# A change to a kernel

A Trainium2 kernel in raw Bass. Each change is traced through the code before it is run; then its result is given, and at the end why.

## The inputs

From the reference program:

~~~python
D_MODEL = 1024
BATCH = 1
SEQ = 1024
DEPTH = 1
CHUNK = 64
D_MIX = D_MODEL
D_CONV = D_MIX // 2
CONV_GROUPS = 8
CONV_WIDTH = 31
HEAD_DIM = 64
N_HEADS = (D_MIX - D_CONV) // HEAD_DIM
N_KV = 2
GROUP = N_HEADS // N_KV
WINDOW = 128
WINDOW_CHUNKS = WINDOW // CHUNK
IN_COLS = 2 * D_CONV + N_HEADS * HEAD_DIM + 2 * N_KV * HEAD_DIM
N_EXPERTS = 32
TOP_K = 4
D_FF = D_MODEL
SWIGLU_LIMIT = 7.0
SWIGLU_ALPHA = 1.702
EXPERT_BLOCK = 128
EPS = 1e-5
kernel_name = "hybrid_conformer_swa_sink_moe_block"
_drawn_inputs = setup_inputs
def setup_inputs(seed: int = 0) -> dict:
    key = jax.random.key(seed)
    ks = jax.random.split(key, 20)
    f32 = jnp.float32
    nrm = lambda k, shape, s: jax.random.normal(k, shape, f32) * s
    return {
        "x": nrm(ks[0], (BATCH, SEQ, D_MODEL), 1.0),
        "norm1_g": 1.0 + nrm(ks[1], (D_MODEL,), 0.02),
        "w_in": nrm(ks[2], (D_MODEL, IN_COLS), D_MODEL ** -0.5),
        "conv_w": nrm(ks[3], (CONV_WIDTH, D_CONV), CONV_WIDTH ** -0.5),
        "conv_b": nrm(ks[4], (D_CONV,), 0.02),
        "conv_ln_g": 1.0 + nrm(ks[5], (D_CONV,), 0.02),
        "conv_ln_b": nrm(ks[6], (D_CONV,), 0.02),
        "q_norm_g": 1.0 + nrm(ks[7], (HEAD_DIM,), 0.02),
        "k_norm_g": 1.0 + nrm(ks[8], (HEAD_DIM,), 0.02),
        "sinks": nrm(ks[9], (N_HEADS,), 1.0),
        "w_out": nrm(ks[10], (D_MIX, D_MODEL), D_MIX ** -0.5),
        "norm2_g": 1.0 + nrm(ks[11], (D_MODEL,), 0.02),
        "router_w": nrm(ks[12], (D_MODEL, N_EXPERTS), D_MODEL ** -0.5),
        "router_b": nrm(ks[13], (N_EXPERTS,), 0.01),
        "w1": nrm(ks[14], (N_EXPERTS, D_MODEL, 2 * D_FF), D_MODEL ** -0.5),
        "b1": nrm(ks[15], (N_EXPERTS, 2 * D_FF), 0.02),
        "w2": nrm(ks[16], (N_EXPERTS, D_FF, D_MODEL), D_FF ** -0.5),
        "b2": nrm(ks[17], (N_EXPERTS, D_MODEL), 0.02),
    }
def setup_inputs(seed=0):
    import zlib
    import numpy as np
    out = dict(_drawn_inputs(seed))
    spreads = {}
    factors = {'q_norm_g': 6.055, 'k_norm_g': 3.577, 'sinks': 4.121, 'b1': 5.498, 'b2': 6.289}
    for name, (base, spread) in spreads.items():
        noise = np.random.default_rng([zlib.crc32(name.encode()), seed]).standard_normal(out[name].shape)
        drawn = base * np.exp(spread * noise) if base else spread * noise
        out[name] = __import__('jax').numpy.asarray(drawn.astype(out[name].dtype))
    for name, factor in factors.items():
        out[name] = (out[name] * factor).astype(out[name].dtype)
    return out
~~~

## The kernel

This version passes the check below. Parts that the changes do not touch are left out, as marked.

~~~python
from contextlib import ExitStack
import numpy as np
import concourse.bass as bass
from concourse import mybir
P = 128
SEQ, D = 1024, 1024
NT = SEQ // P
KD = D // P
D_CONV, WIDTH = 512, 31
CT = D_CONV // P
PAD = WIDTH - 1
HD, NH, NKV = 64, 8, 2
GROUP = NH // NKV
QKV = NH * HD + 2 * NKV * HD
CHUNK = 64
WIN = 3 * CHUNK
NE, TOPK, FF = 32, 4, 1024
MT = FF // P
SLOTS = 256
WIDTHS = [128, 136, 144, 152, 176, 192, 256]
QG_ROWS = 32
QUADS = (SLOTS - P) // QG_ROWS
TQ = 64
QMAX = NE + SEQ * TOPK // SLOTS
QROW = D // 4 + NE
# ... lines 26 to 28 left out
HALF = 512
BANK_PAIRS = ((0, 2), (1, 3))
def hybrid_block(nc, x, norm1_g, w_in, conv_w, conv_b, conv_ln_g, conv_ln_b, q_norm_g, k_norm_g, sinks,
# ... lines 32 to 37 left out
    rows_d = nc.dram_tensor("token_rows", [SEQ, ROW], f32, kind="Internal").ap()
    quads_d = rows_d.rearrange("s (q c) -> (s q) c", q=4)
    out_q = out2.rearrange("s (q c) -> (s q) c", q=4)
    with ExitStack() as ctx:
        ctx.enter_context(nc.allow_non_contiguous_dma(reason="small constants"))
        def sb(name, shape, dt=f32):
            return ctx.enter_context(nc.sbuf_tensor(name, shape, dt))
        def sem(name):
            return ctx.enter_context(nc.semaphore(name))
        KW = 256
        arena = sb("arena", [P, 184 * KW + 192])
        def part(kib, *shape):
            at = int(kib * KW)
            n = int(np.prod(shape))
            flat = arena[:, at:at + n]
            if len(shape) == 1:
                return flat
            if len(shape) == 2:
                return flat.rearrange("p (a b) -> p a b", a=shape[0])
            return flat.rearrange("p (a b c) -> p a b c", a=shape[0], b=shape[1])
        w1_sb = part(0, KD, 2 * FF)
        w2_sb = part(64, MT, D)
        xT = part(96, KD, SLOTS)
        act = part(104, MT, SLOTS)
        g1 = part(120, 2, SLOTS)
        sg = part(122, 2, SLOTS)
        l1 = part(124, 2, SLOTS)
# ... lines 65 to 71 stand in the diff
        zeros = part(140, D)[0:2, :]
        onehot = part(152.5, 1024).bitcast(bf16).rearrange("p (t s) -> p t s", t=NT)
        qs = part(0, QKV - NKV * HD)
        sq = part(2.5, QKV - NKV * HD)
        qn = part(5, GROUP + 1, NKV, HD)
        qT = part(7.5, GROUP, P)
        S = part(9.5, NH, WIN)
        prob = part(15.5, NH, SLOTS)
# ... lines 80 to 82 left out
        sigb = part(56, 2, HALF)
        valb = part(60, 2, HALF)
        w_cv = part(64, KD, 2 * D_CONV)
        w_o = part(64, KD, D)
        uT = part(96, KD, SEQ)
        hb = part(96, 4, D)
        vrow = part(112, 2, ROW)
        zT = part(128, CT, PAD + SEQ)
        sqT = part(56, CT, HALF)
        xh = part(128, 2, D)
        vT = part(136, KD, P)
        sqx = part(24, D)
        hsq = part(121, D)
        cT = part(144.5, CT, SEQ)
        aT = part(160.5, CT, SEQ)
        xin = part(144.5, NT, D)
        kT = part(176.5, CHUNK + SEQ)
# ... lines 100 to 103 left out
        b2_rows = part(160, D)
        b2_q = part(164, D // 4)
        ident = sb("ident", [P, P])
        ones_f = sb("ones_f", [P, P])
        ones_ln = sb("ones_ln", [P, P])
        ones_b = sb("ones_b", [P, P], bf16)
        tri_b = sb("tri_b", [P, P], bf16)
        iota_s = sb("iota_s", [P, SLOTS], bf16)
        iota_e = sb("iota_e", [P, NE])
        tokcode = sb("tokcode", [P, NT, 2], bf16)
        tokid = sb("tokid", [P, NT])
# ... lines 115 to 133 left out
        ix8 = sb("ix8", [P, 8], u32)
        ixf = sb("ixf", [P, 8])
        mk = sb("mk", [P, 2, NE])
        eg = sb("eg", [P, NE])
        gg = sb("gg", [P, NE])
# ... lines 139 to 147 stand in the diff
        given = sb("given", [P, P])
        least = sb("least", [P, P])
        iota_c = sb("iota_c", [P, P])
        dead = sb("dead", [P, 1])
        wraps = sb("wraps", [P, 1])
        place = sb("place", [P, TQ])
        tc = sb("tc", [P, 9])
        diag = sb("diag", [P, 4 * TQ])
        tabI = sb("tabI", [P, 3 * TQ + 4], i32)
        baseB = sb("baseB", [P, 64])
        r8 = sb("r8", [P, NT])
# ... lines 159 to 166 left out
        idxq_pass = sb("idxq_pass", [P, QUADS], i32)
        idxq_cur = sb("idxq_cur", [P, QUADS], i32)
        gq_pass = sb("gq_pass", [P, QUADS])
        gq_cur = sb("gq_cur", [P, QUADS])
        idxf = sb("idxf", [P, 2])
        spots = sb("spots", [P, 2, 4])
        idx_q = sb("idx_q", [P, 8], i32)
        copies = sb("copies", [P, P])
        quad = sb("quad", [P, 4])
        quad_id = sb("quad_id", [P, 1])
# ... lines 177 to 182 left out
        bank = [ctx.enter_context(nc.psum_tensor(f"bank{b}", [P, HALF], f32)) for b in range(8)]
        x_in = [sem(f"x_in{t}") for t in range(NT)]
        wcv_in, wqkv_in, wo_in = [sem(f"wcv_in{i}") for i in range(2)], sem("wqkv_in"), sem("wo_in")
        first_tap, gate_mm, val_mm, rden_ready, s_clear = (
            sem(n) for n in ("first_tap", "gate_mm", "val_mm", "rden_ready", "s_clear"))
        rows_in, small_in = sem("rows_in"), sem("small_in")
        xh_in = [sem(f"xh_in{i}") for i in range(2)]
        b2_in, ident_ready, consts = sem("b2_in"), sem("ident_ready"), sem("consts")
        g1_in, g1_mm, g1_done = sem("g1_in"), sem("g1_mm"), sem("g1_done")
        cols_mm, cols_done, b1_mm, b1_done = sem("cols_mm"), sem("cols_done"), sem("b1_mm"), sem("b1_done")
        xsq, xss, xrs, u_ready = sem("xsq"), sem("xss"), sem("xrs"), sem("u_ready")
        ut_mm, ut_act, ut_dve = sem("ut_mm"), sem("ut_act"), sem("ut_dve")
        glu_mm, glu_ev, z_ready = sem("glu_mm"), sem("glu_ev"), sem("z_ready")
        q_mm, kv_mm, q_ev, kv_ev = sem("q_mm"), sem("kv_mm"), sem("q_ev"), sem("kv_ev")
        hss, hrs, qn_ready = sem("hss"), sem("hrs"), sem("qn_ready")
        qt_mm, qt_ev, s_mm, s_ev = sem("qt_mm"), sem("qt_ev"), sem("s_mm"), sem("s_ev")
        m_ready, e_ready, p_ready = sem("m_ready"), sem("e_ready"), sem("p_ready")
        pt_mm, pt_ev, o_mm, o_ev = sem("pt_mm"), sem("pt_ev"), sem("o_mm"), sem("o_ev")
        conv_done, mean_mm, cen_done, csq_done, var_mm = (sem(n) for n in (
            "conv_done", "mean_mm", "cen_done", "csq_done", "var_mm"))
        lvar, lrs, ln_mm, cn_done, mix_ready = (sem(n) for n in ("lvar", "lrs", "ln_mm", "cn_done", "mix_ready"))
        wo_mm, h_half, h_ready, h_sq, h_rs, v_ready = (sem(n) for n in (
            "wo_mm", "h_half", "h_ready", "h_sq", "h_rs", "v_ready"))
        vt_mm, vt_ev, lg_mm, lg_neg, eg_ready, gate_ready, mask_ready, lt_mm, lt_ev, fold_ready = (
            sem(n) for n in ("vt_mm", "vt_ev", "lg_mm", "lg_neg", "eg_ready", "gate_ready", "mask_ready", "lt_mm", "lt_ev",
                             "fold_ready"))
# ... lines 209 to 220 stand in the diff
        hid_mm, hid_free, g1_ready, sg_ready, sg_free, act_ready = (sem(n) for n in (
            "hid_mm", "hid_free", "g1_ready", "sg_ready", "sg_free", "act_ready"))
        yt_mm, yt_ev, yq_mm, yq_ev, yq_ready = (sem(n) for n in ("yt_mm", "yt_ev", "yq_mm", "yq_ev", "yq_ready"))
        added, quad_added, all_landed = sem("added"), sem("quad_added"), sem("all_landed")
        pool_past = sem("pool_past")
        dve_own, act_own, pool_own, dve_loop = sem("dve_own"), sem("act_own"), sem("pool_own"), sem("dve_loop")
# ... lines 227 to 232 left out
        def store_rows(sp, t):
            sp.wait_ge(h_ready, t + 1)
            sp.dma_start(out2[t * P:(t + 1) * P, :], hb[:, t % 4, :]).then_inc(h_out[t % 4], 16)
# ... lines 236 to 239 left out
        def load_w1(sp, c, e):
            src = expert(w1, e)
            for side in range(2):
                lo = side * FF + c * HALF
                sp.dma_start(w1_sb[:, :, lo:lo + HALF],
                             src[:, lo:lo + HALF].rearrange("(k p) n -> p k n", p=P)).then_inc(w1_in[c], 16)
        def load_w2(sp, c, e):
            src = expert(w2, e)
            sp.dma_start(w2_sb[:, :, c * HALF:(c + 1) * HALF],
                         src[:, c * HALF:(c + 1) * HALF].rearrange("(k p) n -> p k n", p=P)).then_inc(w2_in[c], 16)
        def load_b2(sp, e):
            src = b2[e:e + 1, :] if isinstance(e, int) else b2[ds(e, 1), :]
            sp.dma_start(b2_rows, src.to_broadcast([P, D])).then_inc(b2_in, 16)
            for j in range(4):
                sp.dma_start(b2_q[j * QG_ROWS:(j + 1) * QG_ROWS, :],
                             src[:, j * (D // 4):(j + 1) * (D // 4)].to_broadcast([QG_ROWS, D // 4])).then_inc(b2_in, 16)
        @block.sync
        def _(sp):
            def rows(v, n):
# ... lines 259 to 262 left out
            def load_cv(i, lo, n):
                for side in range(2):
                    at = side * D_CONV + lo
                    sp.dma_start(w_cv[:, :, at:at + n], w_in[:, at:at + n].rearrange("(k p) n -> p k n", p=P)
                                 ).then_inc(wcv_in[i], 16)
            as_rows = [(rows30[8:16, :], rows(norm2_g, 8)),
                       (rows30[16:20, :], rows(conv_b, 4)), (rows30[20:24, :], rows(conv_ln_g, 4)),
                       (rows30[24:28, :], rows(conv_ln_b, 4)),
                       (rows30[28:29, 0:HD], rows(q_norm_g, 1)), (rows30[28:29, HD:P], rows(q_norm_g, 1)),
                       (rows30[29:30, 0:HD], rows(k_norm_g, 1)), (rows30[29:30, HD:P], rows(k_norm_g, 1)),
                       (rows_cw[0:WIDTH, :], conv_w)]
            assert len(as_rows) == N_ROWS - 1
            small = [(rows_b1, b1.rearrange("e (m c) -> (e m) c", c=P).rearrange("(g r) c -> r g c", r=P)),
                     (rw[:], router_w.rearrange("(k p) e -> p k e", p=P)),
                     (sink[:], rows(sinks, 1).to_broadcast([P, NH])),
# ... lines 278 to 281 left out
            for dst, src in as_rows:
                sp.dma_start(dst, src).then_inc(rows_in, 16)
            load_x(range(4, NT))
            for dst, src in small:
                sp.dma_start(dst, src).then_inc(small_in, 16)
# ... lines 287 to 290 left out
            for g in range(NKV):
                lo = D_CONV + g * GROUP * HD
                sp.dma_start(w_o[g * HD:(g + 1) * HD, CT:KD, :],
                             w_out[lo:lo + GROUP * HD, :].rearrange("(j p) n -> p j n", p=HD)).then_inc(wo_in, 16)
            sp.wait_ge(conv_done, 2)
            sp.dma_start(g2_row, norm2_g.rearrange("(o n) -> o n", o=1).to_broadcast([P, D])).then_inc(g2_in, 16)
            for t in range(NT):
                if t >= 2:
                    sp.wait_ge(h_ready, t - 1)
# ... lines 300 to 313 left out
            for h in range(2):
                sp.wait_ge(gath_in[h], 16)
# ... lines 316 to 342 left out
        def gather_first(pool):
            pool.wait_ge(idx_ready, 1)
            pool.sem_inc(pool_past, 1)
            for h in range(2):
                pool.indirect_dma_start(out=gath[:, h, :], out_offset=None, in_=rows_d,
                                        in_offset=bass.IndirectOffsetOnAxis(ap=idx_next[:, h:h + 1], axis=0)
                                        ).then_inc(gath_in[h], 16)
# ... lines 350 to 363 left out
        def _(pool):
            own = [0]
            def link(ins):
                own[0] += 1
                ins.then_inc(pool_own, 1)
                pool.wait_ge(pool_own, own[0])
            def rsqrt_mean(dst, src, n, done):
                w = src.shape[-1]
                link(pool.tensor_scalar(src, src, 1.0 / n, EPS, ALU.mult, ALU.add))
                pool.tensor_tensor(dst, src, mhalf[:, 0:w], ALU.pow).then_inc(done, 1)
# ... lines 374 to 403 left out
            def glu(i):
                pool.wait_ge(glu_ev, 2 * (i + 1))
                c, h = divmod(i, 2)
                pool.tensor_tensor(zT[:, c, PAD + h * HALF:PAD + (h + 1) * HALF], sigb[:, i % 2, :],
                                   valb[:, i % 2, :], ALU.mult).then_inc(z_ready, 1)
# ... lines 409 to 426 left out
            for t in range(NT):
                pool.wait_ge(h_sq, t + 1)
# ... lines 429 to 432 left out
            for i in range(4):
                pool.wait_ge(h_out[i], 16 * (NT // 4))
# ... lines 435 to 442 left out
            def landed(pool, q):
                pool.wait_ge(added, q * 16 + 16)
                pool.wait_ge(quad_added, pool.snap(wide, min_val=0, max_val=QMAX) * (16 * QUADS) + 16)
# ... lines 446 to 463 left out
        def act_pass(a, q):
            q8 = a.snap(q * 8)
            q2 = a.snap(q * 2)
            for m in range(MT):
                a.wait_ge(g1_ready, q8 + m + 1)
                a.wait_ge(sg_free, q8 + m + 1)
                a.activation(sg[:, m % 2, :], g1[:, m % 2, :], ACT.Sigmoid, scale=ALPHA).then_inc(sg_ready, 1)
            def take_rows(b):
                a.wait_ge(yt_mm, q2 + b + 1)
# ... lines 473 to 475 left out
                lo = b * HALF
                a.activation(ytok[:, lo:lo + HALF], bank[4 + b][:], ACT.Copy, scale=gate_cur[:, 0:1]).then_inc(yt_ev, 1)
            def take_quads():
                a.wait_ge(yq_mm, q + 1)
                for g in range(QUADS):
                    src, at = quad_bank(g)
# ... lines 482 to 487 left out
        def _(a):
            own = [0]
            def link(ins):
                own[0] += 1
                ins.then_inc(act_own, 1)
                a.wait_ge(act_own, own[0])
# ... lines 494 to 517 left out
            def take_val(i, src):
                a.activation(valb[:, i % 2, :], src[:], ACT.Copy).then_inc(glu_ev, 1)
# ... lines 520 to 530 left out
            def take_q(s):
                a.wait_ge(q_mm, s + 1)
                a.activation(qs[:, 0:HALF], bank[4][:], ACT.Copy)
                a.activation(sq[:, 0:HALF], bank[4][:], ACT.Square).then_inc(q_ev, 1)
            def take_kv(s):
# ... lines 536 to 540 left out
                a.activation(vv[:, s, :], bank[5][:, P:2 * P], ACT.Copy).then_inc(kv_ev, 1)
# ... lines 542 to 546 left out
            def take_scores(s):
# ... lines 548 to 551 left out
                lo = CHUNK if s == 0 else 0
# ... lines 553 to 574 left out
            def take_PT(s):
                for g in range(NKV):
                    a.wait_ge(pt_mm, 3 * s + g + 1)
                    a.activation(PTc[:, g * GROUP:(g + 1) * GROUP, :],
                                 bank[g][:].rearrange("p (j q) -> p j q", j=GROUP), ACT.Copy).then_inc(pt_ev, 1)
# ... lines 580 to 586 left out
            def squares(h):
                if h == 1:
                    a.wait_ge(var_mm, 1)
                for c in range(CT):
                    a.wait_ge(cen_done, CT * h + c + 1)
                    a.activation(sqT[:, c, :], cT[:, c, h * HALF:(h + 1) * HALF], ACT.Square).then_inc(csq_done, 1)
# ... lines 593 to 632 left out
            def h_square(t):
                a.wait_ge(h_ready, t + 1)
                if t >= 1:
                    a.wait_ge(h_sq, t)
                a.activation(hsq, hb[:, t % 4, :], ACT.Square, accum_out=ss[:, 2, t:t + 1]
                             ).then_inc(h_sq, 1)
            def take_vT(t, sides=(0, 1)):
                if t >= 1:
                    a.wait_ge(lt_mm, t)
                for b in sides:
                    a.wait_ge(vt_mm, 2 * t + b + 1)
                    a.activation(vT[:, 4 * b:4 * b + 4, :], bank[4 + b][:].rearrange("p (k q) -> p k q", k=4),
                                 ACT.Copy).then_inc(vt_ev, 1)
            def take_lT(t):
                a.wait_ge(lt_mm, t + 1)
                a.activation(lgT[:], bank[6][:, 0:P], ACT.Copy).then_inc(lt_ev, 1)
# ... lines 649 to 662 left out
                    swish(1)
                if 1 <= t < NT - 1:
                    gate_exp(t - 1)
            take_vT(NT - 1, (0,))
            gate_exp(NT - 2)
# ... lines 668 to 687 stand in the diff
            with a.Fori(0, n_pass) as q:
                act_pass(a, q)
        OWN = 32
        FIRST_Q = SLOTS + 8
        def take_codes(v):
            return v.tensor_copy(idf[:], bank[2][:, SLOTS:SLOTS + 4])
        def take_idx(v, dst):
            codes = idf[:].rearrange("p (h c) -> p c h", c=2)
            return v.scalar_tensor_tensor(dst, codes[:, 0], float(P), codes[:, 1], ALU.mult, ALU.add)
        def dve_pass(v, q, e, e_next, prep, one_hots):
            q8 = v.snap(q * 8)
            q32 = v.snap(q * OWN)
            own = [0]
            def link(ins):
                own[0] += 1
                ins.then_inc(dve_loop, 1)
                v.wait_ge(dve_loop, q32 + own[0])
            link(v.tensor_copy(b1c[:], b1T[:, ds(e * (2 * MT), 2 * MT)]))
            def hidden_a(m):
                r = m % 2
                if m >= 2:
                    v.wait_ge(act_ready, q8 + (m - 1))
                v.wait_ge(hid_mm, q8 + m + 1)
                v.tensor_scalar(g1[:, r, :], bank[r][:, 0:SLOTS], b1c[:, m:m + 1], LIMIT, ALU.add, ALU.min
                                ).then_inc(g1_ready, 1)
                v.tensor_scalar(l1[:, r, :], bank[r][:, SLOTS:], b1c[:, MT + m:MT + m + 1], LIMIT + 1.0,
                                ALU.add, ALU.min).then_inc(hid_free, 1)
            def hidden_b(m):
                r = m % 2
                v.wait_ge(sg_ready, q8 + m + 1)
                own[0] += 1
                v.tensor_tensor(tt[:, r, :], g1[:, r, :], sg[:, r, :], ALU.mult).then_inc(dve_loop, 1)
                v.wait_ge(dve_loop, q32 + own[0])
                v.sem_inc(sg_free, 1)
                v.scalar_tensor_tensor(act[:, m, :], l1[:, r, :], 1.0 - LIMIT, tt[:, r, :], ALU.max, ALU.mult
                                       ).then_inc(act_ready, 1)
            link(prep(rank[:, :, ds(e_next, 1)].rearrange("p t o -> p (t o)"), baseB[:, ds(q + 1, 1)]))
            one_hots()
            hidden_a(0)
            for m in range(1, MT):
# ... lines 728 to 732 left out
                if m == 2:
# ... lines 734 to 736 left out
                    v.tensor_copy(idxq_pass[:], idx_q[:, QUADS:])
                    link(v.tensor_copy(idx_pass[:], idx_next[:]))
                    v.tensor_copy(idx_next[:], idxf[:]).then_inc(idx_ready, 1)
                    v.tensor_tensor(spots[:], idxf[:].unsqueeze(2).to_broadcast([P, 2, 4]),
                                    quad[:].unsqueeze(1).to_broadcast([P, 2, 4]), ALU.mult).then_inc(spots_ready, 1)
                if m == 3:
                    v.wait_ge(spread_mm, q + 2)
                    v.tensor_scalar(idx_q[:], bank[6][:, 16:24], 4.0, quad_id[:], ALU.mult, ALU.add
                                    ).then_inc(idx_q_ready, 1)
                if m == 4:
                    v.wait_ge(all_landed, q + 1)
                    v.tensor_copy(idx_cur[:], idx_pass[:, 0:1])
                    v.tensor_copy(idxq_cur[:], idxq_pass[:])
                    v.tensor_copy(gq_cur[:], gq_pass[:])
                    link(v.tensor_copy(gate_cur[:], gate_pass[:]))
# ... lines 752 to 757 stand in the diff
                    ins.then_inc(xt_ev, 1)
            next_gates = gath_q[:, :, ds(e_next + D // 4, 1)].rearrange("p g o -> p (g o)")
            v.tensor_copy(gq_pass[:], next_gates[:, QUADS:])
            link(v.tensor_tensor(gsel[:], next_gates[:, 0:QUADS], quad[:], ALU.mult))
            link(v.tensor_reduce(gate_pass[:], gsel[:], AX.X, ALU.add))
            v.sem_inc(dve_loop, OWN - own[0])
            v.wait_ge(b2_in, q * 80 + 80)
            def add_b2(b):
                v.wait_ge(yt_ev, q * 2 + b + 1)
                y = ytok[:, b * HALF:(b + 1) * HALF]
                return v.scalar_tensor_tensor(y, b2_rows[:, b * HALF:(b + 1) * HALF], gate_cur[:, 0:1], y, ALU.mult, ALU.add)
            add_b2(0)
            v.wait_ge(yq_ev, q + 2)
            for g in range(QUADS):
                last = v.scalar_tensor_tensor(ytq[:, g, :], b2_q, gq_cur[:, g:g + 1], ytq[:, g, :], ALU.mult, ALU.add)
# ... lines 773 to 775 left out
        def _(v):
            own = [0]
            def link(ins):
                own[0] += 1
                ins.then_inc(dve_own, 1)
                v.wait_ge(dve_own, own[0])
            v.wait_ge(g1_mm, 1)
            v.tensor_copy(cols[:, G1:G1 + KD], bank[7][:, 0:KD]).then_inc(g1_done, 1)
            def norm_x(t):
                v.wait_ge(xrs, t + 1)
                v.tensor_scalar(xin[:, t, :], xin[:, t, :], rs[:, 0, t:t + 1], None, ALU.mult).then_inc(u_ready, 1)
            def take_uT(g):
                h, k = divmod(g, KD)
                v.wait_ge(ut_mm, g + 1)
                v.tensor_scalar(uT[:, k, h * HALF:(h + 1) * HALF], turned_bank(g)[:], col(G1 + k), None, ALU.mult
# ... lines 791 to 797 left out
            link(v.tensor_reduce(fold[:], ident[:].rearrange("p (g e) -> p e g", g=4), AX.X, ALU.add))
            v.tensor_copy(copies[:].rearrange("p (q e) -> p q e", q=4), fold[:].unsqueeze(1).to_broadcast([P, 4, NE])
                          ).then_inc(fold_ready, 1)
            link(v.tensor_reduce(quad[:], ident[:].rearrange("p (g e) -> p g e", g=4), AX.X, ALU.add))
            link(v.scalar_tensor_tensor(quad_id[:], quad[:, 2:3], 2.0, quad[:, 1:2], ALU.mult, ALU.add))
            link(v.scalar_tensor_tensor(quad_id[:], quad[:, 3:4], 3.0, quad_id[:], ALU.mult, ALU.add))
# ... lines 804 to 807 left out
            v.tensor_copy(cols[:, CW:CW + CT * WIDTH], bank[3][:, CW:CW + CT * WIDTH]).then_inc(cols_done, 1)
            for g in range(KD + 1, 2 * KD, 2):
                take_uT(g)
            v.wait_ge(consts, 1)
            v.wait_ge(fold_ready, 1)
# ... lines 813 to 818 stand in the diff
                v.tensor_scalar(rw[:, k, :], rw[:, k, :], col(G2 + k), None, ALU.mult)
            v.wait_ge(b1_mm, 1)
            link(v.tensor_copy(b1T[:], bank[2][:]))
            b1v = b1T[:].rearrange("p (e s) -> p e s", e=NE)
            v.tensor_scalar_add(b1v[:, :, MT:], b1v[:, :, MT:], 1.0).then_inc(b1_done, 1)
# ... lines 824 to 830 left out
            def tap(c, lo, hi, j):
                v.wait_ge(first_tap, 2 * c + hi)
                lo, n = lo * HALF, (hi - lo) * HALF
                out_ = cT[:, c, lo:lo + n]
                link(v.scalar_tensor_tensor(out_, zT[:, c, lo + j:lo + j + n], col(CW + c * WIDTH + j), out_,
                                            ALU.mult, ALU.add))
# ... lines 837 to 843 left out
            def norm_qk(s, blocks):
# ... lines 845 to 852 left out
                v.tensor_tensor(qn[:, 0:GROUP], qs[:, 0:HALF].rearrange("p (g j d) -> p j g d", g=NKV, j=GROUP),
                                r[:, 0:NH].rearrange("p (g j) -> p j g", g=NKV).unsqueeze(3)
                                .to_broadcast([P, GROUP, NKV, HD]), ALU.mult)
                v.tensor_tensor(qn[:, GROUP], qs[:, HALF:HALF + P].rearrange("p (g d) -> p g d", g=NKV),
                                r[:, NH:10].unsqueeze(2).to_broadcast([P, NKV, HD]), ALU.mult).then_inc(qn_ready, 1)
            def softmax_a(s):
# ... lines 859 to 862 left out
                v.tensor_tensor(sd[:], sink[:], mx[:], ALU.subtract).then_inc(m_ready, 1)
# ... lines 864 to 867 left out
            def center(h):
                v.wait_ge(mean_mm, h + 1)
                for c in range(CT):
                    t_ = cT[:, c, h * HALF:(h + 1) * HALF]
                    v.tensor_tensor(t_, t_, bank[5][:], ALU.subtract).then_inc(cen_done, 1)
# ... lines 873 to 875 left out
            def rescale(h):
                v.wait_ge(ln_mm, h + 1)
                v.wait_ge(cen_done, CT * (h + 1))
                for c in range(CT):
                    t_ = cT[:, c, h * HALF:(h + 1) * HALF]
                    v.tensor_tensor(t_, t_, bank[4][:], ALU.mult).then_inc(cn_done, 1)
# ... lines 882 to 910 left out
            def residual(t, sides=(0, 1)):
                v.wait_ge(xh_in[t % 2], 16 * (t // 2 + 1))
                if t >= 4:
                    v.wait_ge(h_out[t % 4], 16 * (t // 4))
                for b in sides:
                    v.wait_ge(wo_mm, 2 * t + b + 1)
                    v.tensor_tensor(hb[:, t % 4, b * HALF:(b + 1) * HALF], bank[mixed_bank(t) + b][:],
                                    xh[:, t % 2, b * HALF:(b + 1) * HALF], ALU.add).then_inc(h_ready if b else h_half, 1)
            def norm_v(t):
# ... lines 920 to 926 left out
                dst = (vrow[:, t % 2, :].rearrange("p (q c) -> p q c", q=4)[:, :, 0:D // 4]
                       .rearrange("p q (k r) -> p q k r", k=KD))
                for g in range(4):
                    v.scalar_tensor_tensor(dst[:, g], src[:, g], rs[:, 2, t:t + 1], gain[:, g], ALU.mult, ALU.mult)
            def route(t):
                v.wait_ge(lg_mm, t + 1)
                v.wait_ge(h_rs, t + 1)
                link(v.scalar_tensor_tensor(lg[:], bank[6][:, P:P + NE], rs[:, 2, t:t + 1], rb[:], ALU.mult, ALU.add))
# ... lines 935 to 938 left out
                link(v.tensor_scalar(mk[:, 0, :], iota_e[:], ixf[:, 0:1], None, ALU.is_equal))
                for k in range(1, TOPK):
                    dst = Mf[:, t, :] if k == TOPK - 1 else mk[:, k % 2, :]
                    link(v.scalar_tensor_tensor(dst, iota_e[:], ixf[:, k:k + 1], mk[:, (k - 1) % 2, :],
                                                ALU.is_equal, ALU.add))
                v.tensor_copy(Mb[:, t, :], Mf[:, t, :]).then_inc(mask_ready, 1)
                v.wait_ge(eg_ready, t + 1)
                link(v.tensor_tensor(gg[:], eg[:], Mf[:, t, :], ALU.mult))
                link(v.tensor_reduce(gs[:, 1:2], gg[:], AX.X, ALU.add))
# ... lines 948 to 953 stand in the diff
                    softmax_b(NT - 1)
                    deviation(1)
                    rescale(1)
                norm_v(t)
                if t >= 1:
                    route(t - 1)
            residual(NT - 1, (0,))
            route(NT - 2)
            residual(NT - 1, (1,))
# ... lines 963 to 985 stand in the diff
            take_idx(v, idxf[:])
            ROUNDS = P // NE
            left, tier, circ, keys, hits = (cand[:, i, :] for i in range(5))
            EXPERT, BASE, OWN_KEY, OWN_CIRC, AT, RUN, WRAP, TIER, PACK = range(9)
            def t1(c):
                return tc[:, c:c + 1]
            link(v.tensor_tensor(left.rearrange("p (j e) -> p j e", j=ROUNDS), nE[:].unsqueeze(1).to_broadcast([P, ROUNDS, NE]),
                                 given[:].rearrange("p (j e) -> p j e", j=ROUNDS), ALU.subtract))
            link(v.tensor_scalar(tier, left, float(WIDTHS[0]), None, ALU.is_gt))
            for n in WIDTHS[1:-1]:
                link(v.scalar_tensor_tensor(tier, left, float(n), tier, ALU.is_gt, ALU.add))
            link(v.tensor_tensor(hits, left, least[:], ALU.is_le))
            link(v.scalar_tensor_tensor(tier, hits, float(TQ), tier, ALU.mult, ALU.add))
            v.tensor_reduce(dead[:], hits, AX.X, ALU.add)
            link(v.tensor_scalar(circ, tier, tier[:, 0:1], None, ALU.subtract))
            link(v.tensor_scalar(keys, circ, 0.0, float(len(WIDTHS)), ALU.is_lt, ALU.mult))
            v.tensor_reduce(wraps[:], keys, AX.X, ALU.max)
            link(v.tensor_tensor(circ, circ, keys, ALU.add))
            link(v.scalar_tensor_tensor(keys, circ, float(P), iota_c[:], ALU.mult, ALU.add))
            link(v.tensor_tensor(hits, keys, ident[:], ALU.mult))
            link(v.tensor_reduce(t1(OWN_KEY), hits, AX.X, ALU.add))
            v.tensor_scalar(t1(OWN_CIRC), t1(OWN_KEY), qcol[:], 1.0 / P, ALU.subtract, ALU.mult)
            link(v.tensor_scalar(hits, keys, t1(OWN_KEY), None, ALU.is_lt))
            link(v.tensor_reduce(t1(AT), hits, AX.X, ALU.add))
            link(v.tensor_scalar(hits, circ, t1(OWN_CIRC), None, ALU.is_equal))
            v.tensor_reduce(t1(RUN), hits, AX.X, ALU.add)
            link(v.tensor_tensor(t1(WRAP), t1(OWN_CIRC), tier[:, 0:1], ALU.add))
            link(v.scalar_tensor_tensor(t1(PACK), t1(WRAP), float(P), t1(RUN), ALU.mult, ALU.add))
            link(v.tensor_scalar(t1(TIER), t1(WRAP), float(len(WIDTHS)), -float(len(WIDTHS)), ALU.is_ge, ALU.mult))
            link(v.tensor_tensor(t1(TIER), t1(TIER), t1(WRAP), ALU.add))
            link(v.tensor_scalar(place[:], iota_c[:, 0:TQ], t1(AT), None, ALU.is_equal))
            for i, c in enumerate((EXPERT, TIER, PACK, BASE)):
                last = v.tensor_scalar(diag[:, i * TQ:(i + 1) * TQ], place[:], t1(c), None, ALU.mult)
            last.then_inc(diag_ready, 1)
            v.wait_ge(tab_mm, 1)
            v.tensor_copy(tabI[:, 0:3 * TQ], bank[1][:, 0:3 * TQ])
            v.tensor_copy(baseB[:], bank[1][:, 3 * TQ:4 * TQ])
            v.tensor_scalar(tabI[:, 3 * TQ + 1:3 * TQ + 2], wraps[:], 0.0, 1.0, ALU.is_gt, ALU.add)
            v.tensor_scalar(tabI[:, 3 * TQ:3 * TQ + 1], dead[:], -1.0, float(P), ALU.mult, ALU.add).then_inc(tab_ready, 1)
            for h in range(2):
                v.wait_ge(gath_in[h], 16)
            v.tensor_copy(gate_pass[:], gath[:, 0, D // 4:D // 4 + 1])
            v.tensor_scalar(spots[:, 0, :], quad[:], idxf[:, 1:2], None, ALU.mult)
# ... lines 1029 to 1042 stand in the diff
            n_pass = v.value_load(tabI[0:1, 3 * TQ:3 * TQ + 1], min_val=NE, max_val=QMAX)
            with v.Fori(0, n_pass) as q:
                e = v.value_load(tabI[0:1, ds(q, 1)])
                e_next = v.value_load(tabI[0:1, ds(q + 1, 1)])
# ... lines 1047 to 1053 stand in the diff
                    pe.wait_ge(w1_in[m // 4], q32)
                pe.wait_ge(hid_free, q8 + m + 1)
                for side in range(2):
# ... lines 1057 to 1063 stand in the diff
                last.then_inc(hid_mm, 1)
                if m == 1:
                    slots_to_tokens(q + 2, halves)
                if m == 3:
                    pe.wait_ge(spots_ready, q + 2)
                    mm(bank[6][:, 16:24], copies[:], spots[:].rearrange("p h g -> p (h g)"), start=True,
                       stop=True).then_inc(spread_mm, 1)
            def down_rows(b):
                pe.wait_ge(w2_in[b], q16)
                pe.wait_ge(yt_ev, q2)
                for m in range(MT):
                    if b == 0:
                        pe.wait_ge(act_ready, q8 + m + 1)
                    last = mm(bank[4 + b][:], act[:, m, 0:P], w2_sb[:, m, b * HALF:(b + 1) * HALF],
                              start=m == 0, stop=m == MT - 1)
                last.then_inc(yt_mm, 1)
            def down_quads(groups):
                pe.wait_ge(w2_in[1], q16)
                pe.wait_ge(yq_ev, q + 1)
                for g in range(groups):
                    dst, at = quad_bank(g)
                    lo = P + g * QG_ROWS
                    for m in range(MT):
                        for j in range(4):
                            last = mm(dst[j * QG_ROWS:(j + 1) * QG_ROWS, at:at + D // 4], act[:, m, lo:lo + QG_ROWS],
                                      w2_sb[:, m, j * (D // 4):(j + 1) * (D // 4)], start=m == 0, stop=m == MT - 1)
# ... lines 1090 to 1097 left out
        def _(pe):
            mm = pe.matmul
            pe.wait_ge(ident_ready, 1)
            pe.wait_ge(g1_in, 16)
            pe.transpose(bank[7][:, 0:KD], rows30[0:KD, :], ident[0:KD, 0:KD]).then_inc(g1_mm, 1)
            def trans_first():
                for t in range(4):
                    pe.wait_ge(u_ready, t + 1)
                    for k in range(KD):
                        if t == 0 and k == KD - 1:
                            pe.wait_ge(g1_done, 1)
                        last = pe.transpose(turned_bank(k)[:, t * P:(t + 1) * P], xin[:, t, k * P:(k + 1) * P], ident[:])
                        if t == 3:
                            last.then_inc(ut_mm, 1)
            def turn_cols():
                pe.wait_ge(rows_in, 16 * (N_ROWS - 1))
                pe.wait_ge(ut_dve, 2)
                pe.transpose(bank[3][:, 0:30], rows30[0:30, :], ident[0:30, 0:30])
                for c in range(CT):
                    last = pe.transpose(bank[3][:, CW + c * WIDTH:CW + (c + 1) * WIDTH], rows_cw[0:WIDTH, c * P:(c + 1) * P],
                                        ident[0:WIDTH, 0:WIDTH])
# ... lines 1119 to 1134 left out
            def gated(i, side, dst, ks=range(KD), turned=None):
                c, h = divmod(i, 2)
                lo = side * D_CONV + c * P
# ... lines 1138 to 1184 left out
            def trans_q(s):
# ... lines 1186 to 1193 left out
                pe.transpose(bank[7][:, 0:P], flat[:, GROUP, :], ident[:]).then_inc(qt_mm, 1)
# ... lines 1195 to 1236 left out
            def out_half(t, part_, sides=(0, 1), ins=range(CT)):
                if part_ == 0 and 0 in ins:
# ... lines 1239 to 1248 left out
                    if t >= 3:
                        pe.wait_ge(h_ready, t - 1)
# ... lines 1251 to 1258 left out
            def mean_sum(h, lo, hi):
# ... lines 1260 to 1264 left out
                pe.wait_ge(conv_done, 2 if h == 1 and hi == CT else 1)
# ... lines 1266 to 1269 left out
            def var_sum(h, t):
# ... lines 1271 to 1276 left out
                for c in range(CT):
                    last = mm(bank[4][:, t:t + 1], sqT[:, c, t * P:(t + 1) * P], ones_ln[:, 0:1], start=c == 0,
# ... lines 1279 to 1281 left out
            def spread(h):
                pe.wait_ge(lrs, h + 1)
                for t in range(NT // 2):
                    last = pe.transpose(bank[4][:, t * P:(t + 1) * P], lnr[:, h, t:t + 1].to_broadcast([P, P]), ident[:])
# ... lines 1286 to 1323 left out
            pe.wait_ge(fold_ready, 1)
            def keep_busy(n):
                for _ in range(n):
                    mm(bank[3][:, 0:SLOTS], ident[:], b1T[:, 0:SLOTS], start=True, stop=True)
# ... lines 1328 to 1333 stand in the diff
                if u == 1:
                    pe.wait_ge(o_ev, NT)
                for b in sides:
                    if u >= 1:
                        pe.wait_ge(vt_ev, 2 * u)
                    if u == 0 and b == 1:
                        pe.wait_ge(pt_ev, 3 * NT)
                    pe.wait_ge(h_ready if b else h_half, u + 1)
                    for k in range(4):
                        c = 4 * b + k
                        last = pe.transpose(bank[4 + b][:, k * P:(k + 1) * P], hb[:, u % 4, c * P:(c + 1) * P], ident[:])
                    last.then_inc(vt_mm, 1)
            def logits(u):
                pe.wait_ge(vt_ev, 2 * u + 2)
                if u >= 1:
                    pe.wait_ge(lg_neg, u)
                for j in range(2):
                    for g in range(4):
                        last = mm(bank[6][g * NE:(g + 1) * NE, 0:P], rw[:, 4 * j + g, :], vT[:, 4 * j + g, :],
# ... lines 1353 to 1382 left out
            out_half(NT - 1, 1, (0,))
            logits(NT - 2)
            out_half(NT - 1, 1, (1,), range(2))
            turn_rows(NT - 1, (0,))
# ... lines 1387 to 1409 stand in the diff
                    for t in range(NT):
                        last = mm(bank[2][:, SLOTS + 2 * h:SLOTS + 2 * h + 2], onehot[:, t, h * P:(h + 1) * P], tokcode[:, t, :],
                                  start=t == 0, stop=t == NT - 1)
# ... lines 1413 to 1440 stand in the diff
            done = pe.alloc_register("passes_done")
            pe.reg_mov(done, 0)
            with pe.Fori(0, n_laps) as lap:
                lap_base = pe.snap(lap * (len(WIDTHS) * P))
                def passes(begin, end, n, halves):
                    with pe.Fori(begin, end):
                        q = pe.snap(done, min_val=0, max_val=QMAX - 1)
                        pe_pass(pe, q, n, halves, slots_to_tokens)
                        pe.reg_add(done, done, 1)
                for i, n in enumerate(WIDTHS):
                    first = pe.snap(done, min_val=0, max_val=QMAX)
                    entry = pe.value_load(tabI[0:1, ds(first + 2 * TQ, 1)])
                    entry = pe.snap(entry - lap_base)
                    with pe.If(entry < (i + 1) * P):
                        length = pe.snap(entry - i * P, min_val=1, max_val=QMAX)
# ... lines 1456 to 1463 left out
def kernel(**inputs):
# ... lines 1465 to 1472 left out
    out = nc.dram_tensor("out", (1, SEQ, D), mybir.dt.float32, kind="ExternalOutput").ap()
# ... lines 1474 to 1476 left out
~~~

## The check

Each version is built for the chip and then run in the instruction-level simulator with its race detector on. The run must end, and the outputs must be finite and agree with the reference within bounds. A version can fail by a data race, a semaphore race, a deadlock, NaN or inf, wrong values, a read of memory that it has not written, or a refusal by the build. The simulator fills memory that was never written with NaN and refuses most reads of bytes that still belong to an earlier tile. The race detector takes semaphore waits and drains, with what follows from them, as order. Queue order serves between TensorE's matmuls and transposes, except in the row-tile case below; on another engine it does not order a compute instruction's write after an earlier compute instruction's read, whatever the distance. It also counts as data races, when nothing orders them, two engines on one PSUM bank and 32-partition quadrant, reads included; two matmuls from different row tiles of one tiling mode into one bank and quadrant; and two Pool instructions in which different Q7 cores both read or both write the same 16 partitions, the cores being counted from each operand's start partition. A wait on an engine's compute instruction covers its earlier compute instructions. Most reads of SBUF or PSUM bytes last written under another tensor's name are refused, padding included.

## Change 1, to the kernel above

~~~diff
--- before.py
+++ after.py
@@ -65,7 +65,6 @@
         tt = part(126, 2, SLOTS)
         gath = part(128, 2, ROW)
         gath_q = part(128, 8, QROW)
-        first_tok = part(120, 2, D)
         g2_row = part(140, D)
         ytok = part(144.5, D)
         ytq = part(148.5, QUADS, D // 4)
@@ -139,9 +138,8 @@
         gs = sb("gs", [P, 4])
         Mb = sb("Mb", [P, NT, NE], bf16)
         Mf = sb("Mf", [P, NT, NE])
-        pos = sb("pos", [P, NT, NE])
         nE = sb("nE", [P, NE])
-        rka = sb("rka", [P, NT, NE])
+        rtok = sb("rtok", [P, NT])
         rkd = sb("rkd", [P, NT, NE])
         rank = sb("rank", [P, NT, NE])
         cand = sb("cand", [P, 5, P])
@@ -209,12 +207,12 @@
         y_ready = sem("y_ready")
         row_out = [sem(f"row_out{i}") for i in range(2)]
         h_out = [sem(f"h_out{i}") for i in range(4)]
+        early_mm = sem("early_mm")
         rank_mm, diag_ready, tab_mm, tab_ready = (sem(n) for n in ("rank_mm", "diag_ready", "tab_mm", "tab_ready"))
         w1_in = [sem(f"w1_in{c}") for c in range(2)]
         w2_in = [sem(f"w2_in{c}") for c in range(2)]
         oh_ready, idx_mm, idx_ready = sem("oh_ready"), sem("idx_mm"), sem("idx_ready")
         gath_in = [sem(f"gath_in{h}") for h in range(2)]
-        first_tok_ready = sem("first_tok_ready")
         quad_in, g2_in, spots_ready, spread_mm, idx_q_ready = (sem(n) for n in (
             "quad_in", "g2_in", "spots_ready", "spread_mm", "idx_q_ready"))
         xt_mm, xt_ev, cur_ready = sem("xt_mm"), sem("xt_ev"), sem("cur_ready")
@@ -668,20 +666,13 @@
             h_square(NT - 1)
             take_lT(NT - 1)
             gate_exp(NT - 1)
-            a.wait_ge(h_sq, NT)
-            for h in range(2):
-                a.wait_ge(gath_in[h], 16)
-                a.activation(first_tok[:, h, :].rearrange("p (k q r) -> p q k r", k=KD, q=4),
-                             gath[:, h, :].rearrange("p (q c) -> p q c", q=4)[:, :, 0:D // 4]
-                             .rearrange("p q (k r) -> p q k r", k=KD), ACT.Copy
-                             ).then_inc(first_tok_ready, 1)
             for i in range(2):
                 a.wait_ge(h_out[i], 16 * (NT // 4))
-            for i in range(4):
-                a.wait_ge(xt_mm, i + 1)
-                for k in (2 * i, 2 * i + 1):
-                    last = a.activation(xT[:, k, :], bank[6 + i % 2][:, (k % 2) * SLOTS:(k % 2 + 1) * SLOTS], ACT.Copy)
-                last.then_inc(xt_ev, 1)
+            for h in range(2):
+                for b in range(2):
+                    a.wait_ge(xt_mm, 2 * h + b + 1)
+                    a.activation(xT[:, 4 * b:4 * b + 4, h * P:(h + 1) * P],
+                                 bank[6 - 2 * h + b][:].rearrange("p (k s) -> p k s", k=4), ACT.Copy).then_inc(xt_ev, 1)
             a.sem_inc(yq_ev, 1)
             a.wait_ge(tab_ready, 1)
             n_pass = a.value_load(tabI[0:1, 3 * TQ:3 * TQ + 1], min_val=NE, max_val=QMAX)
@@ -752,6 +743,7 @@
                     v.sem_inc(cur_ready, 1)
             hidden_b(MT - 1)
             v.wait_ge(quad_in, q * 128 + 128)
+            v.wait_ge(xt_ev, q * 4 + 4)
             for g in range(8):
                 ins = v.transpose(xT[:, :, g * 32:(g + 1) * 32], gath_q[:, g, 0:D // 4].rearrange("p (k r) -> p k r", k=KD))
                 if g % 2 == 1:
@@ -813,6 +805,7 @@
             link(v.tensor_tensor(lg[:], fold[:], iota_e[:], ALU.mult))
             link(v.tensor_reduce(tc[:, 0:1], lg[:], AX.X, ALU.add))
             link(v.tensor_scalar(tc[:, 1:2], qcol[:], tc[:, 0:1], float(SLOTS // NE), ALU.subtract, ALU.mult))
+            v.tensor_scalar(rtok[:], tokid[:], float(SEQ - 1), None, ALU.subtract)
             v.wait_ge(small_in, 16 * N_SMALL)
             v.wait_ge(cols_done, 1)
             for k in range(KD):
@@ -948,6 +941,14 @@
                 link(v.reciprocal(gs[:, 2:3], gs[:, 1:2]))
                 v.tensor_scalar(vrow[:, t % 2, :].rearrange("p (q c) -> p q c", q=4)[:, :, D // 4:],
                                 gg[:].unsqueeze(1).to_broadcast([P, 4, NE]), gs[:, 2:3], None, ALU.mult).then_inc(gate_ready, 1)
+                link(v.tensor_scalar(rkd[:, t, :], Mf[:, t, :], 1.0, rtok[:, t:t + 1], ALU.subtract, ALU.mult))
+            pos_mm = bank[0][:, 0:NT * NE].rearrange("p (t e) -> p t e", e=NE)
+            def first_ranks(lo, hi):
+                link(v.tensor_tensor(r8[:, lo:hi], pos_mm[:, lo:hi, 0], rkd[:, lo:hi, 0], ALU.add))
+            def first_one_hots(lo, hi):
+                for t in range(lo, hi):
+                    last = v.tensor_scalar(onehot[:, t, :], iota_s[:], r8[:, t:t + 1], None, ALU.is_equal)
+                return last
             for t in range(NT - 1):
                 residual(t)
                 if t == 0:
@@ -963,23 +964,24 @@
             v.wait_ge(lt_mm, NT - 1)
             v.wait_ge(vt_mm, 2 * NT)
             v.tensor_copy(vT[:, 4:8, :], bank[5][:].rearrange("p (k q) -> p k q", k=4)).then_inc(vt_ev, 1)
+            v.wait_ge(early_mm, 1)
+            first_ranks(0, NT - 1)
+            first_one_hots(0, 4)
             norm_v(NT - 1)
             route(NT - 1)
+            first_one_hots(4, NT - 1)
             v.wait_ge(rank_mm, 1)
-            pos_mm = bank[0][:, 0:NT * NE].rearrange("p (t e) -> p t e", e=NE)
-            link(v.tensor_copy(nE[:], bank[0][:, NT * NE:NT * NE + NE]))
-            link(v.scalar_tensor_tensor(rka[:, :, 0], tokid[:], nE[:, 0:1], pos_mm[:, :, 0], ALU.add, ALU.subtract))
-            link(v.tensor_tensor(rkd[:, :, 0], pos_mm[:, :, 0], rka[:, :, 0], ALU.subtract))
-            link(v.tensor_tensor(rkd[:, :, 0], rkd[:, :, 0], Mf[:, :, 0], ALU.mult))
-            link(v.tensor_tensor(r8[:], rka[:, :, 0], rkd[:, :, 0], ALU.add))
+            first_ranks(NT - 1, NT)
+            first_one_hots(NT - 1, NT).then_inc(oh_ready, 1)
             def prep(ranks, base):
                 return v.tensor_scalar(r8[:], ranks, base, None, ALU.subtract)
             def one_hots():
                 for t in range(NT):
                     last = v.tensor_scalar(onehot[:, t, :], iota_s[:], r8[:, t:t + 1], None, ALU.is_equal)
                 last.then_inc(oh_ready, 1)
-            one_hots()
-            v.tensor_copy(pos[:], pos_mm)
+            v.wait_ge(rank_mm, 2)
+            link(v.tensor_copy(nE[:], bank[1][:, NT * NE:NT * NE + NE]))
+            v.tensor_tensor(rank[:], pos_mm, rkd[:], ALU.add)
             v.wait_ge(idx_mm, 1)
             link(take_codes(v))
             take_idx(v, idx_next[:]).then_inc(idx_ready, 1)
@@ -1029,14 +1031,6 @@
             v.tensor_scalar(spots[:, 1, :], quad[:], gath[:, 1, D // 4:D // 4 + 1], None, ALU.mult).then_inc(spots_ready, 1)
             v.sem_inc(hid_free, 2)
             v.sem_inc(sg_free, 2)
-            link(v.tensor_tensor(rka[:], tokid[:].unsqueeze(2).to_broadcast([P, NT, NE]), pos[:], ALU.subtract))
-            link(v.tensor_tensor(rka[:], rka[:], nE[:].unsqueeze(1).to_broadcast([P, NT, NE]), ALU.add))
-            link(v.tensor_tensor(rkd[:], pos[:], rka[:], ALU.subtract))
-            link(v.tensor_tensor(rkd[:], rkd[:], Mf[:], ALU.mult))
-            link(v.tensor_tensor(rank[:], rka[:], rkd[:], ALU.add))
-            v.wait_ge(spread_mm, 1)
-            v.tensor_scalar(idx_q[:, QUADS:], bank[2][:, FIRST_Q:FIRST_Q + QUADS], 4.0, quad_id[:], ALU.mult, ALU.add)
-            link(v.tensor_copy(gq_pass[:], bank[2][:, FIRST_Q + QUADS:FIRST_Q + 2 * QUADS]))
             for i in range(4):
                 v.wait_ge(h_out[i], 16 * (NT // 4))
             v.wait_ge(tab_ready, 1)
@@ -1047,7 +1041,8 @@
                 dve_pass(v, q, e, e_next, prep, one_hots)
         def pe_pass(pe, q, n, halves, slots_to_tokens):
             mm = pe.matmul
-            q2, q4, q8 = pe.snap(q * 2), pe.snap(q * 4 + 4), pe.snap(q * 8)
+            q2, q8 = pe.snap(q * 2), pe.snap(q * 8)
+            q4, q4_low = pe.snap(q * 4 + 4), pe.snap(q * 4 + 2)
             q16, q32 = pe.snap(q * 16 + 16), pe.snap(q * 32 + 32)
             for m in range(MT):
                 if m % 4 == 0:
@@ -1057,7 +1052,7 @@
                     lo = side * FF + m * P
                     for k in range(KD):
                         if m == 0 and side == 0 and k == 0:
-                            pe.wait_ge(xt_ev, q4)
+                            pe.wait_ge(xt_ev, q4 if n > P else q4_low)
                         last = mm(bank[m % 2][:, side * SLOTS:side * SLOTS + n],
                                   w1_sb[:, k, lo:lo + P], xT[:, k, 0:n],
                                   start=k == 0, stop=k == KD - 1)
@@ -1328,6 +1323,12 @@
             def fold_logits(u):
                 pe.wait_ge(lt_ev, u + 1)
                 mm(bank[6][:, P:P + NE], lgT[:], fold[:], start=True, stop=True).then_inc(lg_mm, 1)
+            def rank_terms(t, us, dst=bank[0]):
+                for u in us:
+                    pe.wait_ge(mask_ready, u + 1)
+                    last = mm(dst[:, t * NE:(t + 1) * NE], tri_b[:] if u == t else ones_b[:], Mb[:, u, :],
+                              start=u == 0, stop=u == min(t, NT - 1))
+                return last
             def turn_rows(u, sides=(0, 1)):
                 if u == 0:
                     pe.wait_ge(cn_done, 2 * CT)
@@ -1387,23 +1388,18 @@
             fold_logits(NT - 2)
             out_half(NT - 1, 1, (1,), range(2, CT))
             turn_rows(NT - 1, (1,))
-            keep_busy(1)
+            pe.wait_ge(h_ready, NT)
+            for t in range(NT - 1):
+                last = rank_terms(t, range(t + 1))
+            last.then_inc(early_mm, 1)
             logits(NT - 1)
             keep_busy(1)
             fold_logits(NT - 1)
-            def rank_terms(t, us):
-                for u in us:
-                    pe.wait_ge(mask_ready, u + 1)
-                    last = mm(bank[0][:, t * NE:(t + 1) * NE], tri_b[:] if u == t else ones_b[:], Mb[:, u, :],
-                              start=u == 0, stop=u == min(t, NT - 1))
-                return last
-            pe.wait_ge(h_ready, NT)
-            for t in range(NT - 1):
-                rank_terms(t, range(t + 1))
-            keep_busy(4)
-            rank_terms(NT, range(NT))
+            keep_busy(3)
+            pe.wait_ge(mask_ready, NT)
             rank_terms(NT - 1, range(NT)).then_inc(rank_mm, 1)
-            keep_busy(6)
+            rank_terms(NT, range(NT), bank[1]).then_inc(rank_mm, 1)
+            keep_busy(2)
             def slots_to_tokens(n, halves=2):
                 pe.wait_ge(oh_ready, n)
                 for h in range(halves):
@@ -1413,28 +1409,24 @@
                 last.then_inc(idx_mm, 1)
             slots_to_tokens(1)
             keep_busy(11)
-            def first_x(i, h):
-                if i >= 2 and h == 0:
-                    pe.wait_ge(xt_ev, i - 1)
-                for k in (2 * i, 2 * i + 1):
-                    at = (k % 2) * SLOTS + h * P
-                    last = pe.transpose(bank[6 + i % 2][:, at:at + P], first_tok[:, h, k * P:(k + 1) * P], ident[:])
+            def first_x(h):
+                pe.wait_ge(gath_in[h], 16)
                 if h == 1:
-                    last.then_inc(xt_mm, 1)
-            for h in range(2):
-                pe.wait_ge(first_tok_ready, h + 1)
-                for i in range(2):
-                    first_x(i, h)
-                if h == 0:
-                    keep_busy(3)
-                    pe.wait_ge(diag_ready, 1)
-                    mm(bank[1][:, 0:4 * TQ], ones_f[:], diag[:], start=True, stop=True).then_inc(tab_mm, 1)
-            for h in range(2):
-                first_x(2, h)
+                    pe.wait_ge(vt_ev, 2 * NT)
+                rows = gath[:, h, :].rearrange("p (q c) -> p q c", q=4)
+                for k in range(KD):
+                    last = pe.transpose(bank[6 - 2 * h + k // 4][:, (k % 4) * P:(k % 4 + 1) * P],
+                                        rows[:, :, k * 32:(k + 1) * 32], ident[:])
+                    if k % 4 == 3:
+                        last.then_inc(xt_mm, 1)
+            first_x(0)
+            keep_busy(1)
+            pe.wait_ge(diag_ready, 1)
+            mm(bank[1][:, 0:4 * TQ], ones_f[:], diag[:], start=True, stop=True).then_inc(tab_mm, 1)
+            keep_busy(1)
+            first_x(1)
             pe.wait_ge(tab_ready, 1)
             n_laps = pe.value_load(tabI[0:1, 3 * TQ + 1:3 * TQ + 2], min_val=1, max_val=2)
-            for h in range(2):
-                first_x(3, h)
             pe.wait_ge(spots_ready, 1)
             mm(bank[2][:, FIRST_Q:FIRST_Q + 2 * QUADS], copies[:], spots[:].rearrange("p h g -> p (h g)"), start=True,
                stop=True).then_inc(spread_mm, 1)
~~~

### Trace

1. The diff in order.
- `first_tok` (120 KiB) goes.
- `pos` and `rka` go; `rtok` [P, NT] comes.
- `early_mm` is added and `first_tok_ready` is removed.
- ACT loses its `h_sq` wait and its gath copies. It now drains banks 6, 7, 4, 5 into `xT`.
- `dve_pass` gains `wait_ge(xt_ev, q * 4 + 4)`.
- `rtok` is computed once; `rkd` is computed per tile in `route`.
- `first_ranks` and `first_one_hots` split the first one-hots. `nE` moves to bank 1, and `rank` is written early.
- The DVE tail loses eight lines: five rank lines, the `spread_mm` wait, the `idx_q[:, QUADS:]` write and the `gq_pass` write.
- PE gets `q4_low`, a hoisted `rank_terms` with a `dst`, a new `first_x` reading `gath`, and fewer `keep_busy` matmuls.

2. Rank algebra. The old form gives a member `pos` and a non-member `tokid + nE - pos`. The new form is `pos + (M - 1) * (tokid - 1023)`: a member gets `pos`, a non-member `pos + 1023 - tokid`. If j is a token's index among the non-members, j = tokid - pos runs from 0 to 1023 - nE, so its rank runs from 1023 down to nE. Ranks stay unique and fill the places above nE, so every slot still names one token. The arithmetic holds.

3. `rtok` and `rkd`. `rtok` reads `tokid` after `v.wait_ge(consts, 1)`; the line writing `tokid` is left out. `rkd[:, t, :]` reads `Mf[:, t, :]`, written under `link`, and is itself linked. `rtok` has no link, but linked instructions follow it before the first `route`, and a wait on an engine's compute instruction covers its earlier compute instructions.

4. Bank 0. PE waits `h_ready` 8, writes columns 0 to 223 for t = 0..6, and increments `early_mm`. DVE waits 1 and reads t = 0..6 under `link`. Could PE write column block 7 during that read? PE waits `mask_ready` 8, which DVE raises in `route(7)`, after the linked read. Block 7 then lands before `rank_mm` 1. The totals go to bank 1, columns 256:288, read after `rank_mm` 2, so DVE reading bank 0 does not meet PE in bank 1. The read of all of `pos_mm` for `rank` comes with no PE write to bank 0 until pass 0, and that waits on `hid_free`, incremented later on DVE. No collision in these banks.

5. Does the `early_mm` wait lock up? DVE copies the `vT` half (`vt_ev`) before waiting on it. PE needs `h_ready` 8 and masks 1 to 7, given by `residual(7, (1,))` and `route(6)`, both earlier on DVE. PE then does `logits(7)`, which needs `vt_ev` 16: already raised, or raised by ACT on its own. There is no cycle.

6. One-hot space: 152.5 to 156.5 KiB lies within `cT`. The first four tiles are now written before `norm_v(7)`. PE's projections are queued before the matmul that raises `early_mm`, so the DVE wait covers their reads. `oh_ready` is on the last tile's write and covers the others.

7. ACT and `xT`. `xT` covers 96 to 104 KiB, that is `hb` slots 0 and 1. Is the removed `h_sq` wait missed? Those slots are read by `h_square(4)` and `(5)`; `h_square(7)` waits `h_sq` 7, so both have finished. `h_out[0..1]` covers the stores and `xt_mm` covers PE's reads. The last `hsq` write is ordered before `g1` through `h_rs` 8.

8. `first_x`. For h = 0, k = 0..7 fill banks 6 and 7; for h = 1, banks 4 and 5 after `vt_ev` 16. Slice `rows[:, :, k*32:(k+1)*32]` gives column q*32 + r, the order `first_tok` had. The operand keeps dim 0 as partitions and adds two free dims, which the Trainium skill's SBUF page allows as later element steps; whether the builder objects to its shape is not shown. Pool's next gather into 128 KiB follows the DVE's m = 3 work, which waits on hidden matmuls queued behind `first_x`; its printed wait is left out.

9. `xt_ev`. ACT gives 4, then DVE 4 per pass. At q = 0 with n = 128, PE waits for 2, the low half from ACT; at q = 1 it waits for 6, which is 4 plus the two DVE increments covering g = 0..3, columns 0 to 127. The new DVE wait of 4q + 4 keeps DVE's increments behind ACT's 4. With n = 128, `down_rows` into bank 4 is behind `act_ready`, which needs ACT's sigmoid, queued after the `xT` copies and so covering them. The counts agree.

10. The removed tail. Five lines made `rank`, now replaced. The other three were `v.wait_ge(spread_mm, 1)`, `v.tensor_scalar(idx_q[:, QUADS:], bank[2][:, FIRST_Q:FIRST_Q + QUADS], ...)` and `v.tensor_copy(gq_pass[:], bank[2][:, FIRST_Q + QUADS:...])`. Does anything replace them? No added line names `idx_q`, `gq_pass` or `FIRST_Q`. PE still writes `bank[2][:, FIRST_Q:FIRST_Q + 2 * QUADS]` with `spread_mm` 1, and no printed line reads that result.

11. First trip of `dve_pass`, q = 0. At m = 2, `v.tensor_copy(idxq_pass[:], idx_q[:, QUADS:])` runs. The other printed write of `idx_q` is at m = 3, one step later in the same pass, so columns 4 to 7 are unwritten. At m = 4, `idxq_cur` takes that, and `v.tensor_copy(gq_cur[:], gq_pass[:])` reads `gq_pass`, whose other printed write is after the transposes at the end of the pass. Both are read before written, on every schedule, since DVE runs this in program order.

12. Consequence. `idx_q` and `gq_pass` are their own `sb` tensors, filled with NaN at the start. `gq_cur` scales `b2_q` into `ytq` in pass 0, and `idxq_cur` would steer a quad scatter. A memset among the left-out lines could make the bytes defined, but then slots 128 to 255 of pass 0 would have a constant index and gate; no printed line shows one. At q = 1 both come from the previous pass and are sound.

13. Weighing. Ranks, banks, semaphores and `xT` hold as far as printed. The certain fault is pass 0's read of `idx_q[:, 4:8]`, followed by `gq_pass`, both without a writer. It is met first at m = 2 as a read of unwritten memory; NaN through `gq_cur` is the next form, wrong values a third. The forecast is a failure by an unwritten read.

Verdict before the run: it reads memory that it has not written, or goes out of bounds (chance of passing: 4 in 100).

### Result

The version was refused by the build.

~~~text
AssertionError: matmul: the stationary operand (lhsT) lowers to [[47296, 128], [288, 4], [1, 32]], which must be a [K, M] pattern with exactly one free dimension (got 3 dims including the partition dim); slice or rearrange lhsT so its free dims merge (the compiler back end: "RHS AP can only have one free dimension")
  line 1466, in kernel: hybrid_block(nc, *args, out)
  line 1092, in hybrid_block: @block.tensor
  line 1422, in _: first_x(0)
  line 1418, in first_x: last = pe.transpose(bank[6 - 2 * h + k // 4][:, (k % 4) * P:(k % 4 + 1) * P],
~~~

## Trying a fix

The message refuses the stationary operand of `pe.transpose` in `first_x(0)`. Its pattern has 128 partitions, then 4 quarters at step 288 (`QROW`), then 32 elements at step 1: two free dimensions where one is allowed. Change 1 set this off by reading `gath` directly; `first_tok` had made each chunk contiguous. One quarter, `rows[:, j, k * 32:(k + 1) * 32]`, has one free dimension. Four identity matmuls per chunk can put them on partitions 32j to 32j + 31, as `logits` places its groups, with no ACT copy restored. No other printed transpose has such an operand. Behind the refusal stands the fault of steps 10 to 13: pass 0 reads `idx_q[:, QUADS:]` and `gq_pass` unwritten. Their two writes and the `spread_mm` wait must return; the five rank lines need not.

~~~diff
--- before.py
+++ after.py
@@ -1032,4 +1032,7 @@
             v.sem_inc(hid_free, 2)
             v.sem_inc(sg_free, 2)
+            v.wait_ge(spread_mm, 1)
+            v.tensor_scalar(idx_q[:, QUADS:], bank[2][:, FIRST_Q:FIRST_Q + QUADS], 4.0, quad_id[:], ALU.mult, ALU.add)
+            link(v.tensor_copy(gq_pass[:], bank[2][:, FIRST_Q + QUADS:FIRST_Q + 2 * QUADS]))
             for i in range(4):
                 v.wait_ge(h_out[i], 16 * (NT // 4))
@@ -1416,6 +1419,7 @@
                 rows = gath[:, h, :].rearrange("p (q c) -> p q c", q=4)
                 for k in range(KD):
-                    last = pe.transpose(bank[6 - 2 * h + k // 4][:, (k % 4) * P:(k % 4 + 1) * P],
-                                        rows[:, :, k * 32:(k + 1) * 32], ident[:])
+                    for j in range(4):
+                        last = mm(bank[6 - 2 * h + k // 4][j * 32:(j + 1) * 32, (k % 4) * P:(k % 4 + 1) * P],
+                                  rows[:, j, k * 32:(k + 1) * 32], ident[:], start=True, stop=True)
                     if k % 4 == 3:
                         last.then_inc(xt_mm, 1)
~~~

Each stationary operand is now 128 by 32 with one free dimension, and the four outputs fill the same partitions in the same order. All use the full row range, so only column tiles differ, and `xt_mm` still rises four times. The restored wait cannot lock up: DVE raises `tab_ready` and `spots_ready` before it. The remaining risk is a race in the early one-hots or in left-out lines; it weighs less than the evidence for a pass. Chance of passing: 83 in 100.

The patched version passed the check.

The pass confirms that the build accepts the one-quarter operands and that the outputs agree; the patched version was not run on a chip. It cures the refused operand and keeps the direct read of `gath`, giving up transpose mode and 16 instructions for 64 identity matmuls. Both hunks ran together, so the restored writes of `idx_q[:, QUADS:]` and `gq_pass` are not proven necessary by a run of their own.

## Why change 1 failed

The message gives the deciding rule: a matmul's stationary operand, outside the DoubleRow modes, is a [K, M] pattern with exactly one free dimension, and a transpose passes its data as that operand. Before the change, ACT's copy into `first_tok` laid each chunk's 128 words side by side. The second fault has its own rule: a value carried from pass to pass needs a writer before the first pass, and the removed tail was the only printed one.

The trace in hindsight. Step 8 met the operand and let it go. It leaned on the SBUF page's later element steps, which concern access patterns in general, and left the builder's view open. It did not ask which matmul operand the data becomes. The Trainium skill's TensorE page gives `out = in.T @ identity` beside `lhsT.T @ rhs`, which makes the data the stationary side. The removed ACT copy, with its `"p (k q r) -> p q k r"`, was a printed sign that the layout of `gath` did not serve as it stood.

Steps 10 to 12 found a second fault by asking what replaced each removed line. The failing version never reached it, since no program was built. The patched version restores both writes and the wait, so its pass fits those steps without testing them alone. Whether a left-out line also writes those values before pass 0 is not shown. Step 13 ranked that fault first, although a refusal by the build precedes any read.

To carry over. When a change drops a repacking copy and feeds a strided view straight to a transpose, or to a matmul as `lhsT`, work out the lowered steps and counts of that operand: as the stationary side, outside the DoubleRow modes, it must merge to exactly one free dimension.
